# A change to a kernel

A Trainium2 kernel in raw Bass. Each change is traced through the code before it is run; then its result is given, and at the end why.

## The inputs

From the reference program:

~~~python
D_MODEL = 1024
BATCH = 1
SEQ = 256
DEPTH = 2
CHUNK = 64
Q_BLOCK = 128
HEAD_DIM = 64
N_HEADS_FOX = 6
N_HEADS_SB = 5
N_HEADS_DSA = 5
W_FOX = N_HEADS_FOX * HEAD_DIM
W_SB = N_HEADS_SB * HEAD_DIM
W_DSA = N_HEADS_DSA * HEAD_DIM
KV_LATENT = 128
N_IDX_HEADS = 4
IDX_DIM = 64
TOPK_MAX = 256
ROPE_THETA = 500000.0
ROPE_DIM = HEAD_DIM // 4
D_FF = 2816
N_BRANCH = 3
EPS = 1e-6
D_IN = 3 * W_FOX + N_HEADS_FOX + 3 * W_SB + W_DSA + KV_LATENT + N_IDX_HEADS * IDX_DIM + IDX_DIM + N_IDX_HEADS + N_BRANCH * D_MODEL
SWA_Q_HEADS = 8
SWA_KV_HEADS = 2
SWA_WINDOW = 128
MOBA_HEADS = 8
MOBA_BLOCK = 256
MOBA_TOPK = 3
MOBA_Q_CHUNK = 32
D_FF_2 = 4 * D_MODEL
ROPE_THETA_2 = 10000.0
NORM_EPS = 1e-6
NEG_INF = -1e30
SWA_Q_W = SWA_Q_HEADS * HEAD_DIM
SWA_KV_W = SWA_KV_HEADS * HEAD_DIM
MOBA_W = MOBA_HEADS * HEAD_DIM
IN_SPLITS = [SWA_Q_W, SWA_KV_W, SWA_KV_W, MOBA_W, MOBA_W, MOBA_W, D_MODEL, D_MODEL]
IN_W = int(sum(IN_SPLITS))
_drawn_inputs = setup_inputs
def setup_inputs(seed=0):
    out = dict(first_inputs(seed))
    for name, value in second_inputs(seed + 1).items():
        if name != "x":
            out[name + "_2"] = value
    return out
def setup_inputs(seed=0):
    import zlib
    import numpy as np
    out = dict(_drawn_inputs(seed))
    spreads = {}
    factors = {'g_kv_latent': 7.096,
     'g_idx_k': 3.031,
     'g_ffn2': 4.048,
     'g_final': 2.805,
     'rms_mix_2': 8.0,
     'q_norm_swa_2': 8.0,
     'k_norm_swa_2': 8.0,
     'q_norm_moba_2': 8.0,
     'k_norm_moba_2': 8.0,
     'swa_sinks_2': 8.0}
    for name, (base, spread) in spreads.items():
        noise = np.random.default_rng([zlib.crc32(name.encode()), seed]).standard_normal(out[name].shape)
        drawn = base * np.exp(spread * noise) if base else spread * noise
        out[name] = __import__('jax').numpy.asarray(drawn.astype(out[name].dtype))
    for name, factor in factors.items():
        out[name] = (out[name] * factor).astype(out[name].dtype)
    return out
~~~

## The kernel

This version passes the check below. Parts that the changes do not touch are left out, as marked.

~~~python
from contextlib import ExitStack
import numpy as np
import concourse.bass as bass
from concourse import mybir
ALU = mybir.AluOpType
ACT = mybir.ActivationFunctionType
AX = mybir.AxisListType
F32 = mybir.dt.float32
F32R = mybir.dt.float32r
I32 = mybir.dt.int32
P = 128
SEQ, D, LAYERS = 256, 1024, 2
NT = SEQ // P
KD = D // P
HD = 64
EPS = 1e-6
SCALE = HD ** -0.5
# ... lines 18 to 22 left out
FF1 = 2816 // P
# ... lines 24 to 36 left out
OUT = [(16, 8), (16, 8), (16, 0)]
# ... lines 38 to 40 left out
SLOTS1 = [(16, 8)] * FF1 + PROJ1 + GATE1 + UP1 + OUT + [(16, 8)] * FF1
SLOTS2 = PROJ2 + GATE2 + UP2 + OUT + [(8, 8)] * FF2
assert len(SLOTS1) % 2 == 0 and len(SLOTS2) % 2 == 0
UP_BANKS = (4, 6, 0, 2)
SLOTS, TURN_LAG = 4, 3
QK_EARLY, QK_LATE = 6, 6
FILL1, FILL_SLOTS1 = FF1 + 6, 10
# ... lines 48 to 64 left out
class LayerSems:
    def __init__(self, sem, parity):
        def one(name):
            return sem(f"{name}_{parity}")
        self.ada_half = [one("ada_half_0"), one("ada_half_1")]
        self.hi_ready = [one("high_a_ready"), one("high_b_ready")]
        self.used = [one("used_a"), one("used_b")]
        self.group_done = one("group_done")
# ... lines 73 to 93 left out
        self.pt_copied = one("pt_copied")
        self.pv_ready = one("pv_ready")
        self.y_done = one("y_done")
        self.prep_ready = one("prep_ready")
        self.prep_copied = one("prep_copied")
        self.tokens_ready = one("tokens_ready")
        self.forget_rows_ready = one("forget_rows_ready")
        self.index_added = one("index_added")
# ... lines 102 to 107 stand in the diff
        self.merged_high = one("merged_high")
        self.merged_ready = one("merged_ready")
        self.sums_ready = one("sums_ready")
        self.y_turned = one("y_turned")
        self.yhi_ready = one("yhi_ready")
        self.ylo_ready = one("ylo_ready")
        self.ada_used = one("ada_used")
        self.ada_hi_ready = one("ada_hi_ready")
# ... lines 116 to 123 left out
class Walk:
    def __init__(self, slots, n0, count, group, groups_before):
        self.tiles = [(n, kind, i, i == slots[n][kind] - 1)
                      for n in range(n0, n0 + count) for kind in (0, 1) for i in range(slots[n][kind])]
        self.group = group
        self.mark = []
        g = groups_before
        for e in range(group - 1, len(self.tiles), group):
            n, kind, _, end = self.tiles[e]
            if end:
                self.mark.append(("ab"[kind], parts_before(slots, kind, n + 1)))
            else:
                g += 1
                self.mark.append(("g", g))
        self.groups_after = g
# ... lines 139 to 152 left out
def feed_forward_steps(eng, tiles, step, chain=None):
# ... lines 154 to 156 left out
    before = chain.n if chain else 0
# ... lines 158 to 169 left out
assert (FF1 - 7) // 2 == ADA_CHUNKS - 1
# ... lines 171 to 184 left out
def gates_of(blk, tick):
    return [g for g, at in enumerate(GATE_TICKS[blk]) if at == tick]
# ... lines 187 to 198 left out
def build(nc, a):
    with ExitStack() as ctx:
        start = 16512
        at = [start]
# ... lines 203 to 213 left out
        hboth = put("h_high_low", [P, KD, 2, SEQ], F32R)
        hhi, hlo = hboth[:, :, 0, :], hboth[:, :, 1, :]
# ... lines 216 to 249 left out
        at[0] = mid
        tok1 = put("tokens_one", [P, NT, 4, 384])
        qk1 = put("q_k_turned_one", [P, 4, 3, SEQ])
        g1 = put("gates_one", [P, 24, SEQ])
# ... lines 254 to 272 left out
        at[0] = mid
        tok2 = put("tokens_two", [P, NT, W_IN2])
        tt2 = put("turned_two", [P, 14, SEQ])
        g2 = put("gates_two", [P, 16, SEQ])
# ... lines 277 to 296 left out
        ps = ctx.enter_context(nc.psum_tensor("psum", [P, 8, 512], F32))
# ... lines 298 to 314 left out
        def now():
            return sets[layer_at[0] % 2]
# ... lines 317 to 325 left out
        SL = {1: SLOTS1, 2: SLOTS2}
# ... lines 327 to 453 left out
        TURNED = {1: lambda i: (tt1[:, i, :], SCALE if i >= 4 else 1.0),
                  2: lambda i: (tt2[:, i, :], SCALE if i < 4 or 6 <= i < 10 else 1.0)}
# ... lines 456 to 458 left out
        G_AT = {1: Walk(SLOTS1, FILL1, FILL_SLOTS1, KD, Walk(SLOTS1, FF1 + 4, 2, KD, 4).groups_after).groups_after,
                2: Walk(SLOTS2, 6, 6, KD, 6).groups_after}
        @block.tensor
        def _(pe):
            state = {}
            def mm3(out, l_hi, l_lo, r_hi, r_lo, start, stop):
                pe.matmul(out, l_hi, r_hi, start=start, stop=False, skip_group_check=True)
                pe.matmul(out, l_hi, r_lo, start=False, stop=False, skip_group_check=True)
                return pe.matmul(out, l_lo, r_hi, start=False, stop=stop, skip_group_check=True)
# ... lines 468 to 476 left out
            def ada_rows(l, n0):
                sems = now()
                def sums():
                    pe.wait_ge(sems.ada_lo_ready, 1 if n0 == 0 else 2)
                    out = ps[0:ADA_ROWS, ADA_BANK, 0:SEQ]
                    for i in range(ADA_ROWS):
                        c, one = slice(i * SEQ, (i + 1) * SEQ), pick_row[:, ADA_ROWS - 1 - i:2 * ADA_ROWS - 1 - i]
                        pe.matmul(out, one, ada_hi[:, c], start=i == 0, stop=False, skip_group_check=True)
                        m = pe.matmul(out, one, ada_lo[:, c], start=False, stop=i == ADA_ROWS - 1, skip_group_check=True)
# ... lines 486 to 489 left out
            def hold(bank, count):
                for _ in range(count):
                    pe.matmul(ps[:, bank, 3 * P:4 * P], ident, ident, start=True, stop=True, skip_group_check=True)
# ... lines 493 to 517 left out
            def feed_forward(l, blk, n0, tiles, gates, extra={}):
                state.setdefault("gated", 0)
                g0 = state["gated"]
                def gate_up(j, p):
# ... lines 522 to 524 left out
                    if not isinstance(j, int) or 0 < j < tiles - 1:
                        tile = [(m, k) for m in range(gates) for k in range(KD)]
                        for m, k in tile:
                            c = (m * KD + k) * P
                            pe.matmul(ps[:, gates * p + m, :], whi[0][:, p, c:c + P],
                                      hboth[:, k, :, :].rearrange("p a b -> p (a b)"),
                                      start=k == 0, stop=False, skip_group_check=True)
                        for m, k in tile:
                            c = (m * KD + k) * P
                            last_mm = pe.matmul(ps[:, gates * p + m, SEQ:2 * SEQ], wlo[0][:, p, c:c + P], hhi[:, k, :],
                                                start=False, stop=k == KD - 1, skip_group_check=True)
                        last_mm.then_inc(now().used[0], 1)
                        return
                    for m in range(gates):
                        for k in range(KD):
# ... lines 540 to 545 left out
                            if isinstance(j, int) and j == tiles - 1:
                                last_mm = mm3(ps[:, bank, 0:SEQ], whi[0][:, p, c:c + P], wlo[0][:, p, c:c + P],
                                              hhi[:, k, :], hlo[:, k, :], k == 0, k == KD - 1)
                                continue
                            pe.matmul(ps[:, bank, :], whi[0][:, p, c:c + P],
                                      hboth[:, k, :, :].rearrange("p a b -> p (a b)"),
                                      start=k == 0, stop=False, skip_group_check=True)
                            last_mm = pe.matmul(ps[:, bank, SEQ:2 * SEQ], wlo[0][:, p, c:c + P], hhi[:, k, :],
                                                start=False, stop=k == KD - 1, skip_group_check=True)
                    last_mm.then_inc(now().used[0], 1)
                def down(j, p, first_tile, last_tile):
# ... lines 557 to 566 left out
                    last_mm.then_inc(now().used[1], 1)
# ... lines 568 to 577 left out
            def enter(l, blk, tile):
                n, kind, i, end = tile
                if i == 0:
                    wait_part(l, blk, kind, n)
            def finish(m, mark_is_group, tile):
                if tile[3]:
                    m.then_inc(now().used[tile[1]], 1)
                elif mark_is_group:
                    m.then_inc(now().group_done, 1)
            def weight(tile):
# ... lines 588 to 595 stand in the diff
                    hi, lo = weight(tile)
                    m = mm3(ps[:, g % 2, 0:SEQ], hi, lo, hhi[:, k, :], hlo[:, k, :], k == 0, k == KD - 1)
                    finish(m, k == KD - 1, tile)
            def project_turned(l, blk, walk, count, copied_before):
                for g in range(count):
                    bank = (g + copied_before) % ROW_BANKS
                    pe.wait_ge(now().proj_copied, g + copied_before + 1 - ROW_BANKS)
                    for k in range(KD):
                        n, kind, _, _ = walk.tiles[g * KD + k]
# ... lines 605 to 610 left out
                        m = mm3(ps[:, bank, 0:SEQ], whi[kind][:, n % 2, c:c + P], wlo[kind][:, n % 2, c:c + P],
                                hhi[:, k, :], hlo[:, k, :], k == 0, k == KD - 1)
                    if kind == 1 or m_in == 1:
                        m.then_inc(now().used[kind], 1)
                    else:
                        m.then_inc(now().group_done, 1)
            def project_rows(l, blk, n0, pairs, pairs_before):
                for pair in range(pairs_before, pairs_before + pairs):
                    for kind in (0, 1):
                        w = (512, 256)[kind]
                        for half in range(2):
                            n = n0 + 2 * (pair - pairs_before) + half
                            wait_part(l, blk, kind, n)
                            for t in range(NT):
# ... lines 625 to 629 left out
                                for i in range(KD // 2):
                                    k = half * (KD // 2) + i
                                    need_h(k)
                                    m = mm3(ps[:, g % ROW_BANKS, 0:w], hhi[:, k, t * P:(t + 1) * P],
                                            hlo[:, k, t * P:(t + 1) * P], whi[kind][:, n % 2, i * w:(i + 1) * w],
                                            wlo[kind][:, n % 2, i * w:(i + 1) * w], k == 0, k == KD - 1)
                                if t == NT - 1:
                                    m.then_inc(now().used[kind], 1)
                                elif half:
                                    m.then_inc(now().group_done, 1)
# ... lines 640 to 647 left out
            def score_operands(item):
                kind, h = item
                q, k_ = {"fox": lambda: (qk1[:, 0, h // 2, :], qk1[:, 1, h // 2, :]),
                         "sb": lambda: (qk1[:, 2, h // 2, :], qk1[:, 3, h // 2, :]),
# ... lines 652 to 661 left out
            def scores(blk, items, ticks_):
                with_forget = items[ticks_[0]][0] == "fox"
                last = {}
                for tick in ticks_:
                    q, k_ = score_operands(items[tick])
                    pe.matmul(ps[:, SCORE_BANKS[tick % 2], 0:P], q[:, 0:P], k_[:, 0:P], start=True,
                              stop=not with_forget, skip_group_check=True)
                if with_forget:
                    for tick in ticks_:
                        pick_h, rows = forget_operands(items[tick])
                        pe.matmul(ps[:, SCORE_BANKS[tick % 2], 0:P], pick_h, rows[:, 0:P],
                                  start=False, stop=True, skip_group_check=True)
                for tick in ticks_:
                    q, k_ = score_operands(items[tick])
                    last[tick] = pe.matmul(ps[:, SCORE_BANKS[tick % 2], P:3 * P], q[:, P:SEQ], k_[:, 0:SEQ], start=True,
                                           stop=not with_forget, skip_group_check=True)
                if with_forget:
                    for tick in ticks_:
                        pick_h, rows = forget_operands(items[tick])
                        last[tick] = pe.matmul(ps[:, SCORE_BANKS[tick % 2], P:3 * P], pick_h, rows[:, 0:SEQ],
                                               start=False, stop=True, skip_group_check=True)
# ... lines 683 to 687 left out
            def item_scores(blk, items, tick):
# ... lines 689 to 700 left out
                if kind == "fox":
                    pe.wait_ge(now().gate_copied, QK_LATE)
# ... lines 703 to 708 left out
                if kind == "ckv":
# ... lines 710 to 712 left out
                    pe.matmul(ps[:, bank, SEQ:2 * SEQ], f[0], consts[:, C_U:C_U + SEQ], start=True, stop=False,
                              skip_group_check=True)
                    m = pe.matmul(ps[:, bank, SEQ + P:2 * SEQ], f[1], consts[:, C_U:C_U + P], start=False, stop=True,
                                  skip_group_check=True)
                elif kind == "kv":
                    for t in range(NT):
                        m = pe.matmul(ps[:, bank, t * P:(t + 1) * P], kvt[:, t * P:(t + 1) * P],
                                      pr()[:, P1_WKV:P1_WKV + P], start=True, stop=True, skip_group_check=True)
# ... lines 721 to 737 left out
            def item_values(blk, items, tick):
# ... lines 739 to 758 left out
                pe.matmul(ps[:, bank, 0:HD], q[:, 0:P], v(0), start=True, stop=True, skip_group_check=True)
                pe.matmul(ps[:, bank, HD:2 * HD], q[:, P:2 * P], v(0), start=True, stop=False, skip_group_check=True)
                pe.matmul(ps[:, bank, HD:2 * HD], q[:, 2 * P:3 * P], v(1), start=False, stop=True,
                          skip_group_check=True).then_inc(now().pv_ready, 1)
            def ticks(l, blk, items, gates, walk):
                pe.wait_ge(now().proj_copied, 8 + QK_EARLY if blk == 1 else 12)
                if blk == 2:
                    pe.wait_ge(now().gain_copied, 2)
                for tick in range(len(items) + TURN_LAG + 1):
                    for g in gates_of(blk, tick):
                        gate_tile(l, blk, walk, g)
                    if tick < len(items) and items[tick]:
                        item_scores(blk, items, tick)
                    item_turn(blk, items, tick - TURN_LAG)
                    item_values(blk, items, tick - TURN_LAG - 1)
                    if tick == len(items) + TURN_LAG - 1:
# ... lines 775 to 781 stand in the diff
                    pe.wait_ge(now().y_done, Y_HEADS[blk][i // 2])
                    if i % 2 == 0 and i // 2 >= 4:
                        pe.wait_ge(now().ylo_ready, i // 2 - 3)
                    for t in range(NT):
                        m = pe.transpose(ps[:, b, (i % 2) * SEQ + t * P:(i % 2) * SEQ + (t + 1) * P],
                                         y[:, t, i * P:(i + 1) * P], ident)
                    if i % 2 == 1 or i == end - 1:
                        m.then_inc(now().y_turned, 1)
            def up_and_out(l, blk, up_walk, tiles, branches, out_n0):
                for f in range(KD):
# ... lines 792 to 794 left out
                    for i in range(tiles):
                        tile = up_walk.tiles[f * tiles + i]
                        enter(l, blk, tile)
                        if f == 0 and i % 2 == 0:
                            pe.wait_ge(now().ylo_ready, i // 2 + 1)
                        hi, lo = weight(tile)
# ... lines 801 to 804 left out
                        finish(m, i == tiles - 1, tile)
                pe.wait_ge(now().up_taken, KD - 2)
                kt_ = 0
                for n in range(out_n0, out_n0 + 3):
                    for kind in (0, 1):
# ... lines 810 to 820 left out
                        for r, t, h in order:
# ... lines 822 to 825 left out
                            m = mm3(ps[:, 4 + 2 * t + h, :], hhi[:, k, t * P:(t + 1) * P],
# ... lines 827 to 831 left out
                        m.then_inc(now().used[kind], 1)
            def spread_gain(bank, count):
                pe.wait_ge(now().diag_ready, count)
                pe.matmul(ps[:, bank, :], ones, diag[:, :, :].rearrange("p a b -> p (a b)"),
                          start=True, stop=True, skip_group_check=True).then_inc(now().spread, 1)
            pe.wait_ge(ident_in, 16)
            ada = None
            for blk in (1, 2):
                for l in range(LAYERS):
                    enter_layer(LAYERS * (blk - 1) + l)
                    state.clear()
                    if blk == 1:
                        norm(ada, behind=0 if l else 14)
                        feed_forward(l, 1, 0, FF1, 2)
                        norm(ada_rows(l, 0))
                        pe.wait_ge(consts_in, 16)
                        project_rows(l, 1, FF1, 2, 0)
                        project_turned(l, 1, Walk(SLOTS1, FF1 + 4, 2, KD, 4), QK_EARLY, 8)
                        pe.wait_ge(params_in[layer_at[0] % 2], 16 * (layer_at[0] // 2 + 1))
                        ticks(l, 1, schedule1(), QK_LATE + 24, Walk(SLOTS1, FILL1, FILL_SLOTS1, KD, 0))
                        turn_y(1, Y_EARLY, YT1)
                        up_and_out(l, 1, Walk(SLOTS1, FF1 + 16, 3, YT1, 0), YT1, 3, FF1 + 19)
                        norm(before=4)
                        feed_forward(l, 1, FF1 + 22, FF1, 2)
                        ada = ada_rows(l, FF1 + 22)
                    else:
# ... lines 858 to 863 left out
                        ticks(l, 2, schedule2(), 16, Walk(SLOTS2, 6, 6, KD, 0))
                        turn_y(2, Y_EARLY, YT2)
                        up_and_out(l, 2, Walk(SLOTS2, 12, 3, YT2, 0), YT2, 2, 15)
# ... lines 867 to 869 left out
        def _(act):
# ... lines 871 to 876 left out
            def split_high(l, blk, kind, n, p=None, j=None, n0=None):
# ... lines 878 to 890 left out
                if j is None and n < 2 and layer_at[0]:
                    last = SL[1 if layer_at[0] <= LAYERS else 2]
                    act.wait_ge(last_layer_sems().used[kind], parts_before(last, kind, len(last) - 1 + n))
                act.wait_ge(land[kind][p], l * (16 * per_layer(blk, kind, p)) + seq * 16
                            + (16 * landed_before(blk, kind, p) + 16))
                if not isinstance(reuse, int) or reuse > 0:
                    act.wait_ge(now().used[kind], reuse)
                act.activation(whi[kind][:, p, 0:width], raw[kind][:, p, 0:width], ACT.Copy).then_inc(now().hi_ready[kind], 1)
            def row_guesses(first=False):
                def square(t, h):
                    if not first:
                        seen(now().x_ready, "x")
                    c = slice(h * 512, (h + 1) * 512)
                    return act.activation(xn[:, t, c], x[:, t, c], ACT.Square, accum_out=ms[:, 2 * t + h:2 * t + h + 1])
                for t in range(NT):
# ... lines 906 to 908 left out
                    chain.also(act.activation(half_ms[:, t:t + 1], ms[:, 2 * t:2 * t + 1], ACT.Identity,
                                              scale=1.0 / D, bias=eps))
# ... lines 911 to 913 left out
                    chain(act.activation(rs0[:, t:t + 1], ms[:, 2 * t + 1:2 * t + 2], ACT.Ln, scale=1.0 / D,
                                         bias=half_ms[:, t:t + 1]))
                    act.activation(rs0[:, t:t + 1], rs0[:, t:t + 1], ACT.Exp, scale=-0.5).then_inc(now().guess_ready, 1)
            def norm(cols, shifts=None, between=None, after=None, first=False):
# ... lines 918 to 922 left out
                for k in range(KD):
# ... lines 924 to 926 left out
                    if shifts is None:
                        if k >= 4:
                            act.wait_ge(now().hlo_ready, before + k - 3)
                        act.activation(hhi[:, k, :], src, ACT.Identity, scale=cols(k)).then_inc(now().hhi_ready, 1)
# ... lines 931 to 943 left out
            def rsqrt(width, scale):
                chain(act.activation(rs0[:, 0:width], ms[:, 0:width], ACT.Ln, scale=scale, bias=eps))
                act.activation(rs0[:, 0:width], rs0[:, 0:width], ACT.Exp, scale=-0.5).then_inc(now().guess_ready, 1)
            eps = small[:, 60:61]
            def feed_forward(l, blk, n0, tiles, gates, extra={}):
                e0 = tiles - 1 if blk == 1 and n0 else 0
                def step(j, p, i):
                    act.wait_ge(now().used[0], j + (n0 + 1))
# ... lines 952 to 954 left out
                    if not closing:
                        act.activation(up_low[:, p, 0:gates, :], ps[:, gates * p:gates * (p + 1), SEQ:2 * SEQ],
                                       ACT.Copy).then_inc(now().low_copied, 1)
                    elif gates == 2:
                        act.activation(ex[:, p, :], ps[:, 2 * p, 0:SEQ], ACT.Tanh, scale=0.5).then_inc(now().act_ready, 1)
                    else:
                        act.activation(ex[:, p, :], ps[:, p, 0:SEQ], ACT.Relu).then_inc(now().act_ready, 1)
                    if gates == 2 and not closing:
                        act.wait_ge(now().up_added, j + (e0 + 1))
                        act.activation(ex[:, p, :], up_sum[:, p, 0, :], ACT.Tanh, scale=0.5).then_inc(now().act_ready, 1)
# ... lines 965 to 975 left out
                    if blk == 1 and i is None and j == tiles - 5:
                        f = 0 if n0 == 0 else 1
                        act.wait_ge(now().ada_half[1], (f + 1) * ADA_CHUNKS)
                        act.activation(ada_hi[:, :], ada_acc[:, :], ACT.Copy).then_inc(now().ada_hi_ready, 1)
# ... lines 980 to 987 left out
            def copy_projection(mark, out, src, scale):
                sem_, val = mark
                act.wait_ge({"a": now().used[0], "b": now().used[1], "g": now().group_done}[sem_], val)
                act.activation(out, src, ACT.Copy, scale=scale).then_inc(now().proj_copied, 1)
            def project_turned(l, blk, n0, groups_before):
                w = Walk(SL[blk], n0, 2, KD, groups_before)
                for g in range(QK_EARLY):
# ... lines 995 to 1000 left out
                    copy_projection(w.mark[g], qk1[:, 2 + s, m, :], ps[:, (g + 8) % ROW_BANKS, 0:SEQ],
                                    SCALE if s == 0 else 1.0)
                    if m == 1:
                        split_high(l, blk, 0, n0 + s + 2)
                return w.groups_after
            def project_rows(l, blk, n0, pairs, pairs_before, during={}):
                for pair in range(pairs_before, pairs_before + pairs):
# ... lines 1008 to 1010 left out
                    for kind in (0, 1):
                        w = (512, 256)[kind]
                        for t in range(NT):
                            g = 4 * pair + 2 * kind + t
                            if t == NT - 1:
                                mark = ("ab"[kind], parts_before(SL[blk], kind, n + 2))
                            else:
                                mark = ("g", 2 * pair + kind + 1)
# ... lines 1019 to 1024 left out
                            copy_projection(mark, out, ps[:, g % ROW_BANKS, 0:w], 1.0)
# ... lines 1026 to 1049 left out
            def item_early(blk, items, tick):
                kind, h = items[tick]
                bank = SCORE_BANKS[tick % 2]
                if kind == "sb":
                    e = count_upto(items, tick, lambda k: k == "sb")
                    act.wait_ge(now().abs_ready, e)
                    chain(act.activation(aux[:, tick % 2, :], aux[:, tick % 2, :], ACT.Exp, scale=-1.0))
                    act.activation(aux[:, tick % 2, :], aux[:, tick % 2, :], ACT.Ln, bias=1.0).then_inc(now().log_ready, 1)
                elif kind in ("ckv", "kv", "turn", "idx"):
                    e = count_upto(items, tick, lambda k: k in ("ckv", "kv", "turn", "idx"))
                    act.wait_ge(now().prep_ready, e)
                    if kind == "ckv":
                        chain.also(act.activation(frow[:, :], ps[:, bank, SEQ:2 * SEQ], ACT.Copy))
                        act.activation(kvt[:, :], ps[:, bank, 0:SEQ], ACT.Identity,
                                       scale=pr()[:, P1_GKV:P1_GKV + 1]).then_inc(now().prep_copied, 1)
                    elif kind == "kv":
                        act.activation(kvv[:, :, :].rearrange("p t c -> p (t c)"), ps[:, bank, 0:SEQ],
                                       ACT.Copy).then_inc(now().prep_copied, 1)
# ... lines 1068 to 1071 left out
                    else:
                        todo = TURNS[blk][h]
                        for q, (i, _, w) in enumerate(todo):
                            dst, scale = TURNED[blk](i)
                            m = act.activation(dst[0:w, :], ps[0:w, bank, (i % 2) * SEQ:(i % 2 + 1) * SEQ], ACT.Copy,
                                               scale=scale)
                            if q < len(todo) - 1:
                                chain.also(m)
                        m.then_inc(now().prep_copied, 1)
            def item_copy(blk, items, tick):
                if tick < 0 or tick >= len(items) or not items[tick] or items[tick][0] not in HEADS:
                    return
                e = count_upto(items, tick, lambda k: k in HEADS)
                act.wait_ge(now().pt_ready, e)
                act.activation((pts if blk == 1 else pts2)[:, e % 2, :], ps[:, 4 + e % 2, 0:384],
# ... lines 1087 to 1103 stand in the diff
                    item_copy(blk, items, tick - TURN_LAG - 1)
                    stick_exp(items, tick - 1)
                    if tick in TOKEN_WORK_ACT[blk]:
                        TOKEN_WORK_ACT[blk][tick]()
                    for g in gates_of(blk, tick):
                        if g % 3 == 0:
                            split_high(l, blk, 1, n0 + g // 3 + 1)
                        gate_tile(blk, walk, g)
# ... lines 1112 to 1116 left out
                return walk.groups_after
            def token_exp_log():
                act.wait_ge(now().tok_ask, 1)
                chain(act.activation(fsp[:, 1, :, :], fsp[:, 1, :, :], ACT.Exp, scale=-1.0))
# ... lines 1121 to 1126 left out
            def turn_y(blk, tiles):
                for i in range(0, tiles, 2):
                    w = min(2, tiles - i)
                    seen(now().y_turned, "y_turned")
                    act.activation(yhi[:, i:i + w, :].rearrange("p a b -> p (a b)"), ps[:, (i // 2) % 4, 0:w * SEQ],
                                   ACT.Copy, scale=0.5).then_inc(now().yhi_ready, 1)
            def up_and_out(l, blk, n0):
# ... lines 1134 to 1140 left out
                def merged(f):
                    act.wait_ge(now().merged_sum, f + 1)
                    act.activation(hhi[:, f, :], msum[:, f % 2, :], ACT.Copy).then_inc(now().merged_high, 1)
# ... lines 1144 to 1168 left out
            def gain_row(bank, h):
                seen(now().spread, "spread")
                act.activation(gtb[:, h * 512:(h + 1) * 512], ps[:, bank, :], ACT.Copy).then_inc(now().gain_copied, 1)
# ... lines 1172 to 1174 left out
            act.activation(small[:, 16:24], csilu[:, :], ACT.Exp, scale=-1.0).then_inc(setup_chain, 1)
            for blk in (1, 2):
                for l in range(LAYERS):
# ... lines 1178 to 1183 left out
                    if blk == 1:
                        act.wait_ge(params_in[layer_at[0] % 2], 16 * (layer_at[0] // 2 + 1))
                        norm(lambda k: pr()[:, P1_G + k:P1_G + k + 1], first=l == 0, **starts)
                        feed_forward(l, 1, 0, FF1, 2)
                        norm(lambda k: pr()[:, P1_G + 8 + k:P1_G + 9 + k])
                        project_rows(l, 1, FF1, 2, 0)
                        done_groups = project_turned(l, 1, FF1 + 4, 4)
                        w = Walk(SLOTS1, FILL1, FILL_SLOTS1, KD, done_groups)
                        ticks(l, 1, schedule1(), QK_LATE + 24, w, FILL1)
                        turn_y(1, YT1)
                        up_and_out(l, 1, FF1 + 16)
                        norm(lambda k: pr()[:, P1_G + 16 + k:P1_G + 17 + k], after=lambda: split_high(l, 1, 0, FF1 + 23))
                        feed_forward(l, 1, FF1 + 22, FF1, 2)
                    else:
# ... lines 1198 to 1206 left out
                        w = Walk(SLOTS2, 6, 6, KD, 6)
# ... lines 1208 to 1214 left out
        def _(dve):
# ... lines 1216 to 1232 left out
            def newton(width, scale):
                seen(now().guess_ready, "guess")
                w = slice(0, width)
                chain(dve.tensor_scalar(ms[:, w], ms[:, w], scale, EPS, ALU.mult, ALU.add))
                chain(dve.tensor_tensor(rt[:, w], rs0[:, w], ms[:, w], ALU.mult))
                chain(dve.scalar_tensor_tensor(rt[:, w], rt[:, w], -0.5, rs0[:, w], ALU.mult, ALU.mult))
                chain(dve.scalar_tensor_tensor(rstd[:, w], rt[:, w], 1.5, rs0[:, w], ALU.add, ALU.mult))
# ... lines 1240 to 1291 left out
            def feed_forward(l, blk, n0, tiles, gates, extra={}):
# ... lines 1293 to 1296 left out
                def step(j, p, turn):
                    gated = fa if gates == 2 or p == 0 else fq
                    closing = turn is None and j == tiles - 1
                    if gates == 2:
# ... lines 1301 to 1324 left out
                        if closing:
                            gate, up = ps[:, 2 * p, 0:SEQ], ps[:, 2 * p + 1, 0:SEQ]
                        else:
                            gate, up = up_sum[:, p, 0, :], up_sum[:, p, 1, :]
                            dve.wait_ge(now().low_copied, j + (s0 + 1))
                            dve.tensor_tensor(up_sum[:, p, :, :], ps[:, 2 * p:2 * p + 2, 0:SEQ], up_low[:, p, :, :],
                                              ALU.add).then_inc(now().up_added, 1)
# ... lines 1332 to 1388 left out
                for t in range(NT):
                    for h in range(2):
                        sum_complete(t, h, now().used[1], parts_before(SL[blk], 1, n0 + tiles))
                        c = slice(h * 512, (h + 1) * 512)
                        if blk == 1:
                            dve.scalar_tensor_tensor(x[:, t, c], ps[:, 4 + 2 * t + h, :], 0.25, x[:, t, c],
                                                     ALU.mult, ALU.add).then_inc(out_ready, 1)
# ... lines 1396 to 1409 left out
            def gained_residual(t, h, out_ready):
                c = slice(h * 512, (h + 1) * 512)
                chain(dve.tensor_tensor(xn[:, t, c], ps[:, 4 + 2 * t + h, :], gtb[:, c], ALU.mult))
                dve.tensor_tensor(x[:, t, c], x[:, t, c], xn[:, t, c], ALU.add).then_inc(out_ready, 1)
# ... lines 1414 to 1425 left out
            def projections1(l):
                chain.also(dve.memset(y1[:, :, 384 + SB * HD:768], 0.0))
                chain.also(dve.memset(y1[:, :, 768 + DSA * HD:YT1 * P], 0.0))
                row_splits(l, 1, FF1, 0)
                row_splits(l, 1, FF1, 1)
                split_low(l, 1, 1, FF1 + 5)
                tokens1()
                split_low(l, 1, 0, FF1 + 6)
                split_low(l, 1, 1, FF1 + 6)
                tokens1_forget()
                tokens1_index()
                split_low(l, 1, 0, FF1 + 7)
# ... lines 1438 to 1446 left out
            def item_early(blk, items, tick):
# ... lines 1448 to 1450 left out
                if kind in HEADS:
# ... lines 1452 to 1458 left out
                    if kind == "sb":
                        dve.tensor_tensor(s, ps[:, bank, 0:384], m, ALU.add).then_inc(now().scores_taken, 1)
# ... lines 1461 to 1463 left out
                    chain.also(dve.tensor_tensor_reduce(s[:, 0:P], ps[:, bank, 0:P], m[:, 0:P], 1.0, PICKED,
                                                        ALU.add, ALU.max, rowmax[:, tick, 0:1]))
                    dve.tensor_tensor_reduce(s[:, P:3 * P], ps[:, bank, P:3 * P], m[:, P:3 * P], 1.0, PICKED,
                                             ALU.add, ALU.max, rowmax[:, tick, 1:2]).then_inc(now().scores_taken, 1)
# ... lines 1468 to 1475 left out
                elif kind == "ckv":
                    dve.wait_ge(now().prep_copied, 1)
                    for r in (slice(32, 64), slice(96, P)):
                        dve.tensor_tensor(frow[r, :], ps[r, bank, SEQ:2 * SEQ], frow[r, :].bitcast(F32),
                                          ALU.subtract).then_inc(now().forget_rows_ready, 1)
                elif kind == "idx":
                    dve.wait_ge(now().prep_copied, count_upto(items, tick, lambda k: k in PREP))
                    for t, c in ((0, slice(0, P)), (1, slice(P, 3 * P))):
                        base = consts[:, C_CHUNK + c.start:C_CHUNK + c.stop] if h == 0 else iscore[:, c]
                        m = dve.scalar_tensor_tensor(iscore[:, c], s[:, c], tok1[:, t, 1, 320 + h:321 + h], base,
                                                     ALU.mult, ALU.add)
# ... lines 1487 to 1491 left out
            def item_late(items, tick):
# ... lines 1493 to 1497 left out
                chain(dve.scalar_tensor_tensor(u, s, 0.0, u, ALU.max, ALU.add))
                chain.also(dve.tensor_tensor_scan(run[:, 0:P][:, ::-1], u[:, 0:P][:, ::-1], u[:, 0:P][:, ::-1], 0.0,
                                                  ALU.add, ALU.bypass))
                chain(dve.tensor_tensor_scan(run[:, P:3 * P][:, ::-1], u[:, P:3 * P][:, ::-1], u[:, P:3 * P][:, ::-1],
                                             0.0, ALU.add, ALU.bypass))
                dve.tensor_tensor(s, s, run[:, :], ALU.subtract).then_inc(now().stick_ready, 1)
            def item_y(blk, items, tick):
# ... lines 1505 to 1510 left out
                c = {"fox": 0, "sb": 384, "dsa": 768, "swa": 0, "moba": 512}[kind] + h * HD
                src = ps[:, 6 + e % 2, 0:P].rearrange("p (t d) -> p t d", t=NT)
                out = y[:, :, c:c + HD]
                if kind == "sb":
                    dve.tensor_copy(out, src).then_inc(now().y_done, 1)
                    return
                r = rowsum[:, tick, :]
                if kind == "swa":
# ... lines 1519 to 1527 stand in the diff
                        turn_y(0, Y_EARLY)
                    item_y(blk, items, tick - TURN_LAG - 2)
                    for g in gates_of(blk, tick):
                        if g % 3 == 0:
                            split_low(l, blk, 1, n0 + g // 3 + 1)
                    for g in gates_of(blk, tick - 1):
                        if g % 3 == 1 and g < gates - 2:
                            split_low(l, blk, 0, n0 + g // 3 + 2)
                    if tick in TOKEN_WORK[blk]:
                        TOKEN_WORK[blk][tick]()
            def rotate(x1, x2, cos, sin, tmp):
# ... lines 1539 to 1543 left out
                chain(dve.tensor_tensor(x2, tmp[2], tmp[3], ALU.add))
# ... lines 1545 to 1552 left out
            def tokens1():
                dve.wait_ge(now().proj_copied, 8)
                for t in range(NT):
                    lat, key = tok1[:, t, 3, 0:P], tok1[:, t, 2, DSA * HD:DSA * HD + HD]
                    chain(dve.tensor_tensor(iscore[:, 0:P], lat, lat, ALU.mult))
                    chain(dve.tensor_reduce(ms[:, t:t + 1], iscore[:, 0:P], AX.X, ALU.add))
                    chain(dve.tensor_tensor(iscore[:, P:P + HD], key, key, ALU.mult))
                    chain(dve.tensor_reduce(ms[:, 2 + t:3 + t], iscore[:, P:P + HD], AX.X, ALU.add))
# ... lines 1561 to 1563 left out
                chain(dve.tensor_tensor(fsp[:, 0, :, :], tok1[:, :, 1, 324:324 + FOX], bias, ALU.add))
                dve.scalar_tensor_tensor(fsp[:, 1, :, :], fsp[:, 0, :, :], -1.0, fsp[:, 0, :, :], ALU.mult,
                                         ALU.max).then_inc(now().tok_ask, 1)
            def tokens1_forget():
# ... lines 1568 to 1575 left out
                chain(dve.tensor_reduce(folded_id[:, :], ident.rearrange("p (a b) -> p b a", b=32), AX.X, ALU.add))
# ... lines 1577 to 1597 left out
            def top_rounds(t, rounds):
                c = slice(0, P) if t == 0 else slice(P, 3 * P)
# ... lines 1600 to 1604 left out
            def tokens2_squares(c0, heads, copied):
                dve.wait_ge(now().proj_copied, copied)
                for t in range(NT):
                    v = tok2[:, t, c0:c0 + heads * HD]
                    chain(dve.tensor_tensor(sq2[:, 0:heads * HD], v, v, ALU.mult))
                    chain(dve.tensor_reduce(ms[:, t * heads:(t + 1) * heads],
                                            sq2[:, 0:heads * HD].rearrange("p (h d) -> p h d", d=HD), AX.X, ALU.add))
# ... lines 1612 to 1664 left out
            def merge(l, blk, walk, n0, branches, gt):
# ... lines 1666 to 1673 left out
                for f in range(KD):
                    sem_, val = walk.mark[f]
                    dve.wait_ge({"a": now().used[0], "b": now().used[1], "g": now().group_done}[sem_], val)
# ... lines 1677 to 1682 left out
                    dve.scalar_tensor_tensor(
# ... lines 1684 to 1686 left out
                        ALU.add, ALU.mult).then_inc(now().up_taken, 1)
# ... lines 1688 to 1692 left out
                    dve.tensor_tensor(msum[:, f % 2, :], mt[:, 0, :], mt[:, branches - 1, :],
                                      ALU.add).then_inc(now().merged_sum, 1)
# ... lines 1695 to 1702 left out
                for t in range(NT):
                    for h in range(2):
# ... lines 1705 to 1708 left out
                        else:
                            dve.tensor_tensor(x[:, t, c], ps[:, 4 + 2 * t + h, :], x[:, t, c],
                                              ALU.add).then_inc(now().x_ready, 1)
            def modulation_columns(l, blk):
# ... lines 1713 to 1719 left out
                dve.scalar_tensor_tensor(ncol[:, KD:2 * KD], mod[:, 32:40], 1.0, pr()[:, P2_G + 8:P2_G + 16],
                                         ALU.add, ALU.mult).then_inc(now().mod_ready, 1)
# ... lines 1722 to 1814 left out
        both = np.concatenate([t[:, :FF1], t[:, FF1:]], axis=2)
# ... lines 1816 to 1820 left out
    w, at, cut = inputs["w_in"], 0, {}
# ... lines 1822 to 1909 left out
~~~

## The check

Each version is built for the chip and then run in the instruction-level simulator with its race detector on. The run must end, and the outputs must be finite and agree with the reference within bounds. A version can fail by a data race, a semaphore race, a deadlock, NaN or inf, wrong values, a read of memory that it has not written, or a refusal by the build. The simulator fills memory that was never written with NaN and refuses most reads of bytes that still belong to an earlier tile.

## Change 1, to the kernel above

~~~diff
--- before.py
+++ after.py
@@ -102,6 +102,7 @@
         self.tok_ask = one("tok_ask")
         self.tok_answer = one("tok_answer")
         self.gate_copied = one("gate_copied")
+        self.gate_added = one("gate_added")
         self.gates_ready = one("gates_ready")
         self.up_taken = one("up_taken")
         self.merged_sum = one("merged_sum")
@@ -588,8 +589,23 @@
                 n, kind, i, _ = tile
                 return whi[kind][:, n % 2, i * P:(i + 1) * P], wlo[kind][:, n % 2, i * P:(i + 1) * P]
             def gate_tile(l, blk, walk, g):
+                late = QK_LATE if blk == 1 else 0
                 if g >= 2:
-                    pe.wait_ge(now().gate_copied, g - 1)
+                    if g - 2 < late:
+                        pe.wait_ge(now().gate_copied, g - 1)
+                    else:
+                        pe.wait_ge(now().gate_added, g - 1 - late)
+                if g >= late:
+                    tiles = [walk.tiles[g * KD + k] for k in range(KD)]
+                    enter(l, blk, tiles[0])
+                    for k, tile in zip(range(KD), tiles):
+                        pe.matmul(ps[:, g % 2, :], weight(tile)[0], hboth[:, k, :, :].rearrange("p a b -> p (a b)"),
+                                  start=k == 0, stop=False, skip_group_check=True)
+                    for k, tile in zip(range(KD), tiles):
+                        m = pe.matmul(ps[:, g % 2, 0:SEQ], weight(tile)[1], hhi[:, k, :], start=False,
+                                      stop=k == KD - 1, skip_group_check=True)
+                    finish(m, k == KD - 1, tiles[-1])
+                    return
                 for k in range(KD):
                     tile = walk.tiles[g * KD + k]
                     enter(l, blk, tile)
@@ -775,7 +791,7 @@
                         turn_y(blk, 0, Y_EARLY)
             def turn_y(blk, first, end):
                 if first == 0:
-                    pe.wait_ge(now().gate_copied, QK_LATE + 24 if blk == 1 else 16)
+                    pe.wait_ge(now().gate_added, 24 if blk == 1 else 16)
                 y = y1 if blk == 1 else y2
                 for i in range(first, end):
                     b = (i // 2) % 4
@@ -1087,17 +1103,15 @@
                                ACT.Copy).then_inc(now().pt_copied, 1)
             def gate_tile(blk, walk, g):
                 mark = walk.mark[g]
+                if g >= (QK_LATE if blk == 1 else 0):
+                    return
                 act.wait_ge({"a": now().used[0], "b": now().used[1], "g": now().group_done}[mark[0]], mark[1])
-                late = QK_LATE if blk == 1 else 0
-                if g < late:
-                    out, scale = qk1[:, g // 3, g % 3, :], SCALE if g < 3 else 1.0
-                else:
-                    out, scale = (g1 if blk == 1 else g2)[:, g - late, :], 1.0
+                out, scale = qk1[:, g // 3, g % 3, :], SCALE if g < 3 else 1.0
                 act.activation(out, ps[:, g % 2, 0:SEQ], ACT.Copy, scale=scale).then_inc(now().gate_copied, 1)
             def gate_tanh(blk, f):
                 n = BRANCH1 if blk == 1 else BRANCH2
                 g = (g1 if blk == 1 else g2)[:, f * n:(f + 1) * n, :].rearrange("p a b -> p (a b)")
-                act.wait_ge(now().gate_copied, (f + 1) * n + (QK_LATE if blk == 1 else 0))
+                act.wait_ge(now().gate_added, (f + 1) * n)
                 act.activation(g, g, ACT.Tanh, scale=0.5).then_inc(now().gates_ready, 1)
             def ticks(l, blk, items, gates, walk, n0):
                 for tick in range(len(items) + TURN_LAG + 1):
@@ -1519,9 +1533,21 @@
                     chain(dve.tensor_tensor(r, r, sinkexp[:, tick, :], ALU.add))
                 chain(dve.reciprocal(r, r))
                 dve.tensor_tensor(out, src, r.unsqueeze(2).broadcast_to([P, NT, HD]), ALU.mult).then_inc(now().y_done, 1)
+            def gate_sum(blk, walk, g):
+                mark = walk.mark[g]
+                late = QK_LATE if blk == 1 else 0
+                if g < late:
+                    return
+                dve.wait_ge({"a": now().used[0], "b": now().used[1], "g": now().group_done}[mark[0]], mark[1])
+                dve.tensor_tensor((g1 if blk == 1 else g2)[:, g - late, :], ps[:, g % 2, 0:SEQ],
+                                  ps[:, g % 2, SEQ:2 * SEQ], ALU.add).then_inc(now().gate_added, 1)
             def ticks(l, blk, items, gates, n0):
+                walk = (Walk(SLOTS1, FILL1, FILL_SLOTS1, KD, Walk(SLOTS1, FF1 + 4, 2, KD, 4).groups_after) if blk == 1
+                        else Walk(SLOTS2, 6, 6, KD, 6))
                 for tick in range(len(items) + TURN_LAG + 2):
                     item_late(items, tick - 1)
+                    for g in gates_of(blk, tick):
+                        gate_sum(blk, walk, g)
                     if tick < len(items) and items[tick]:
                         item_early(blk, items, tick)
                     if tick == len(items) + TURN_LAG + 1:
~~~

### Trace

1. Hunks in order.
 - `LayerSems` gains `gate_added`.
 - PE `gate_tile`: the bank reuse wait splits between `gate_copied` and `gate_added`. For `g >= late`, 8 matmuls of `weight(tile)[0]` against `hboth` fill `ps[:, g % 2, 0:512]`, then 8 of `weight(tile)[1]` against `hhi` add into columns 0:256.
 - PE `turn_y`: the wait moves to `gate_added`, 24 or 16.
 - ACT `gate_tile`: returns for `g >= late`, so it copies only the late q/k tiles. `gate_tanh` waits on `gate_added`, `(f + 1) * n`.
 - DVE: new `gate_sum` adds `ps[:, g % 2, 0:SEQ]` and `ps[:, g % 2, SEQ:2 * SEQ]` into `g1` or `g2`. `ticks` builds a walk and calls it before `item_early`.

2. `gate_added`. One engine increments it, once per gate tile, in `.then_inc(now().gate_added, 1)`. Block 1 has `QK_LATE + 24` = 30 tiles with late = 6, so 24 increments. Block 2 has 16. `turn_y` waits for exactly 24 or 16. The instances are made per layer parity by `one(...)`; how they are cleared is left out.

3. PE reuse wait. Block 1:
 - g = 2 to 7 has g-2 = 0 to 5, below 6, and waits for `gate_copied` 1 to 6. ACT makes exactly six such increments.
 - g = 8 waits for `gate_added` 8-1-6 = 1, which is the sum of g = 6 in the same bank 0.
 - g = 29 waits for 22, the sum of g = 27, in the same bank 1.
 - Block 2: g = 2 waits for `gate_added` 1, the sum of g = 0.

 The index is right at the seam and at the end.

4. Does entering only `tiles[0]` skip a weight wait? `enter` waits only when `i == 0`. The walk gives ten slots and 30 groups of 8, three groups a slot. The `g % 3` bookkeeping of `split_high` and `split_low` takes two groups from kind 0 and one from kind 1, so each slot is (16, 8). Groups start at (kind 0, i = 0), (kind 0, i = 8), (kind 1, i = 0). An `i == 0` tile is always the first of its group. `PROJ1` and `GATE1` are themselves left out, but `if kind == 1 or m_in == 1` in `project_turned` fits the same shape. `finish` is called with k = 7 and the last tile, so the increment is the one `walk.mark[g]` names.

5. Accumulation. The first matmul of a tile has `start=k == 0` and covers all 512 fp32 columns, one whole bank, which is legal. By the Trainium skill's PSUM page `first_mm` clears the bank's written bits and overwrites. The seven after it add, and the wlo matmuls add into columns 0:256. The left half is hi·hi + lo·hi, the right half is hi·(low part of h). Their sum equals the former `mm3`, so PE's part is algebraically right.

6. Do the added columns 256:512 of banks 0 and 1 meet another user? Scores use `SCORE_BANKS`, whose values are left out; turned probabilities use `4 + e % 2` and outputs `6 + e % 2`. `turn_y` uses banks 0 to 3 and waits for all sums. Before the first tiles, `ticks` waits for `proj_copied` of `8 + QK_EARLY` or 12, the evacuation of the projections. No collision is visible in the printed lines.

7. Deadlock between DVE and PE? At DVE tick t the sums of t need PE's gate tiles of t. PE reaches them after its tick t-1, with `item_turn` of item t-4 and `item_values` of item t-5. Those need ACT's copies through tick t-1 and DVE outputs of earlier ticks: the output bank of item t-5 is reused after item t-7, whose `item_y` stands at DVE tick t-2. PE's scores of tick t follow its gate tiles, and DVE's `item_early(t)` follows the sums in the same order. Two consecutive gates use different banks, and a third waits only for the first, which DVE adds in turn. The kind 1 weight splits for the next slot are issued a slot ahead, `n0 + g // 3 + 1`, and those of kind 0 two slots ahead, `n0 + g // 3 + 2`. No cycle is found in the printed lines.

8. ACT's `gate_tanh` now waits for DVE. DVE's sum wrote the same `g1` bytes, and `(f + 1) * n` covers tiles 0 to (f+1)·n-1, the slice it reads. With the `late` offset gone, the count starts at zero in both blocks. This closes on `act.wait_ge(now().gate_added, (f + 1) * n)`.

9. The DVE walk. For block 1 it starts from `Walk(SLOTS1, FF1 + 4, 2, KD, 4).groups_after`, as `G_AT[1]` does and as ACT's `done_groups` is formed by `project_turned(l, 1, FF1 + 4, 4)`. For block 2 it is `Walk(SLOTS2, 6, 6, KD, 6)`, the same as ACT's. The marks agree, and the wait orders DVE's read after the last matmul of the tile.

10. Operands of `gate_sum`. The instruction is `dve.tensor_tensor(..., ps[:, g % 2, 0:SEQ], ps[:, g % 2, SEQ:2 * SEQ], ALU.add)`. `ps` is `nc.psum_tensor("psum", [P, 8, 512], F32)`, so both tensor inputs lie in PSUM. Is that legal for this engine? The Trainium skill's PSUM page says that a VectorE instruction may take at most one tensor input from PSUM. Given two, trn2 reads the second as zeros and reports no error. The exceptions are pointer scalars and the match-value pairs; `tensor_tensor` with two full [128, 256] streams is neither.

11. Does other code in the kernel do this? The feed-forward has the same split, hi columns and low columns of one bank. There ACT first copies columns `SEQ:2 * SEQ` to `up_low` in SBUF, and DVE adds `ps[:, 2 * p:2 * p + 2, 0:SEQ]` with `up_low[:, p, :, :]`: one PSUM input, one SBUF input. The merge takes one PSUM input against `x`, and `sb` scores add a PSUM tensor to `m`. None of these printed adds takes two PSUM tensors. The new one does, 24 times a layer in block 1 and 16 in block 2.

12. What follows from it. If the builder checks the hardware's rule, the kernel is refused before any run. If it does not and the simulator follows the chip, the second operand reads as zero: every gate loses hi·(low part of h). That leaves finite values with an error of the size of the rounded-away low part of h, which may or may not pass the bounds. It gives no NaN and no hang. Which of the two tools reacts is not shown by the printed lines.

13. Weighing. Semaphore counts, bank reuse, walk marks, accumulation and engine order close. The fault met first is the operand pair of `gate_sum`, which exists on every schedule and is visible when the instruction is built. A refusal for an operand that the hardware rules do not allow is the likeliest outcome, with wrong values next if the build lets it through, and a pass only if neither tool models the limit.

Verdict before the run: the build refuses it (chance of passing: 10 in 100).

### Result

The version was refused by the build.

~~~text
AssertionError: tensor_tensor: in0 and in1 cannot both be in PSUM; an instruction reads at most one non-scalar input from PSUM (copy one to SBUF first)
  line 1228, in build: @block.vector
  line 1800, in _: ticks(l, 1, schedule1(), QK_LATE + 24, FILL1)
  line 1550, in ticks: gate_sum(blk, walk, g)
  line 1542, in gate_sum: dve.tensor_tensor((g1 if blk == 1 else g2)[:, g - late, :], ps[:, g % 2, 0:SEQ],
~~~

## Trying a fix

Step 10 found it: `in0` and `in1` of the refused `tensor_tensor` in `gate_sum` are both halves of PSUM bank `g % 2`. One half must reach SBUF first; copying on DVE into the gate's own slot adds no cross-engine wait. No other printed add repeats the slip.

~~~diff
--- before.py
+++ after.py
@@ -1540,6 +1540,7 @@
                     return
                 dve.wait_ge({"a": now().used[0], "b": now().used[1], "g": now().group_done}[mark[0]], mark[1])
-                dve.tensor_tensor((g1 if blk == 1 else g2)[:, g - late, :], ps[:, g % 2, 0:SEQ],
-                                  ps[:, g % 2, SEQ:2 * SEQ], ALU.add).then_inc(now().gate_added, 1)
+                out = (g1 if blk == 1 else g2)[:, g - late, :]
+                chain(dve.tensor_copy(out, ps[:, g % 2, SEQ:2 * SEQ]))
+                dve.tensor_tensor(out, ps[:, g % 2, 0:SEQ], out, ALU.add).then_inc(now().gate_added, 1)
             def ticks(l, blk, items, gates, n0):
                 walk = (Walk(SLOTS1, FILL1, FILL_SLOTS1, KD, Walk(SLOTS1, FF1 + 4, 2, KD, 4).groups_after) if blk == 1
~~~

The add now reads one PSUM half and the SBUF slot that `chain` has finished writing. `gate_added` still rises 24 or 16 times, after both PSUM reads, so bank reuse stays covered, and no buffer or semaphore is added. The remaining risk is a fault hidden by the refusal: a left-out wait on `gate_copied` above its new total, or a left-out user of columns 256:512 in banks 0 and 1. A pass is more likely than not. Chance of passing: 68 in 100.

The patched version passed the check.

The run confirms that the build accepts the operand pair and that the order around it holds in the simulator; the patched version was not run on a chip. It cures the fault. Each gate sum becomes two dependent DVE instructions, so the single-instruction sum is given up, while ACT still copies none of these tiles. The definition of DVE's `chain` is left out, so that it orders the add after the copy is inferred from its use and from the passing run. No hunk was tested alone, and the printed lines show no other place to mend.

## Why change 1 failed

The deciding rule is the limit of one PSUM tensor input for each VectorE instruction, stated by the Trainium skill's PSUM page and enforced by the builder while it traces the instruction. Before the change these lines were protected because `mm3` formed the complete product in columns 0:256, and ACT copied that one slice out; no add on VectorE was needed.

On a chip. The build refuses this version, so no program exists and nothing reaches a chip.

The trace in hindsight. The forecast of a refusal was right. Steps 10 and 11 decided it, and both hold: the limit on the operands, and the contrast with `up_low`, which is in SBUF before the add.

The result settles the doubt that step 12 left open, which tool reacts: the builder does.

The refused version never ran, so the refusal does not test steps 2 to 9. The patched version keeps the PE hunks, the walk marks and the `turn_y` wait, and its passing run found no fault in their counts, bank use or order. That run bears on the program as a whole. The deadlock argument of step 7 and the bank argument of step 6 still rest partly on left-out lines, among them the values of `SCORE_BANKS`, and the block 1 slot shape in step 4 was inferred from the `g % 3` bookkeeping.

To carry over. When a change gives a VectorE instruction two tensor inputs, check where each lies: at most one may be in PSUM, whichever banks or columns they use. To add two matmul results there, first bring one into SBUF and order the add after that copy, or let TensorE accumulate both in the same PSUM columns, as `mm3` does, so that no add is needed.
